# A change to a kernel

A Trainium2 kernel in Tile. Each change is traced through the code before it is run; then its result is given, and at the end why.

## The inputs

From the reference program:

~~~python
D_MODEL = 1024
BATCH = 1
SEQ = 256
DEPTH = 2
MLA_HEADS = 8
MLA_Q_RANK = 256
MLA_KV_RANK = 128
MLA_NOPE = 64
MLA_ROPE = 32
MLA_V = 64
MOBA_HEADS = 8
MOBA_HEAD_DIM = 64
MOBA_BLOCK = 256
MOBA_TOPK = 3
MOBA_Q_CHUNK = 32
RET_HEADS = 4
RET_QK_DIM = 64
RET_V_DIM = 128
RET_CHUNK = 128
RET_THETA = 10000.0
ROPE_THETA = 500000.0
PARTIAL_ROPE_DIV = 4
ATTN_Q_BLOCK = 128
D_FF = 4 * D_MODEL
NORM_EPS = 1e-6
GN_EPS = 1e-5
NEG_INF = -1e30
MOBA_W = MOBA_HEADS * MOBA_HEAD_DIM
RET_QK_W = RET_HEADS * RET_QK_DIM
RET_V_W = RET_HEADS * RET_V_DIM
MLA_OUT_W = MLA_HEADS * MLA_V
IN_SPLIT_SIZES = (MLA_Q_RANK, MLA_KV_RANK, MLA_ROPE,
                  MOBA_W, MOBA_W, MOBA_W,
                  RET_QK_W, RET_QK_W, RET_V_W, RET_V_W,
                  D_MODEL, D_MODEL, D_MODEL)
IN_COLS = sum(IN_SPLIT_SIZES)
IN_SPLIT_IDX = tuple(int(i) for i in np.cumsum(IN_SPLIT_SIZES)[:-1])
GRID_W = 64
PLE_DIM = 256
EPS = 1e-6
GLA_HEADS = 4
GLA_DK = 128
GLA_DV = 256
def setup_inputs(seed=0):
    out = dict(first_inputs(seed))
    for name, value in second_inputs(seed + 1).items():
        if name != "x":
            out[name + "_2"] = value
    return out
def setup_inputs(seed=0):
    import zlib
    import numpy as np
    out = dict(_drawn_inputs(seed))
    spreads = {}
    factors = {'mla_q_norm': 8.0,
     'mla_kv_norm': 5.047,
     'ret_gn_w': 3.911,
     'ret_gn_b': 3.734,
     'g_q_norm_2': 8.0,
     'g_k_norm_2': 8.0}
    for name, (base, spread) in spreads.items():
        noise = np.random.default_rng([zlib.crc32(name.encode()), seed]).standard_normal(out[name].shape)
        drawn = base * np.exp(spread * noise) if base else spread * noise
        out[name] = __import__('jax').numpy.asarray(drawn.astype(out[name].dtype))
    for name, factor in factors.items():
        out[name] = (out[name] * factor).astype(out[name].dtype)
    return out
~~~

## The kernel

This version passes the check below. Parts that the changes do not touch are left out, as marked.

~~~python
import math
import numpy as np
import concourse.bass as bass
import concourse.tile as tile
from concourse import mybir
F32 = mybir.dt.float32
F32R = mybir.dt.float32r
BF16 = mybir.dt.bfloat16
I32 = mybir.dt.int32
AF = mybir.ActivationFunctionType
ALU = mybir.AluOpType
AX = mybir.AxisListType
P = 128
D = 1024
NT = 2
SEQ = 256
EPS = 1e-6
RS = -0.5 * D**0.5
GN_EPS = 1e-5
NB = dict(wst=4, whi=16, wlo=16, F=10, A=8, N=6, row=3, aT=5, half=2)
NEG = -1e30
FFN = 2816
# ... lines 23 to 42 left out
NCONST = _off
def _constants():
# ... lines 45 to 55 left out
    def tables(dim, theta):
        e = (np.arange(0, dim, 2, dtype=f) / f(dim)).astype(f)
        inv = f(1.0) / np.power(np.float64(theta), e.astype(np.float64)).astype(f)
        ang = np.arange(SEQ, dtype=f)[:, None] * inv[None, :]
        return np.cos(ang), np.sin(ang)
# ... lines 61 to 88 left out
        self.feed, self.key, self.w, self.K, self.cols, self.k0, self.per = feed, key, w, K, cols, k0, per
        self.width = sum(n for _, n in cols)
# ... lines 91 to 103 left out
        self.chunk, self.f, self.K = chunk, f, chunk.K
# ... lines 105 to 109 left out
class _Feed:
# ... lines 111 to 121 left out
    def load_next(self):
        if self.to_load:
            c, k = self.to_load.pop()
            self.loaded.append(self.net.load(c.w, c.k0 + k, min(c.per, c.K - k), c.cols))
# ... lines 126 to 134 left out
    def pump(self):
        if self.to_split and self.free >= 2:
            self.split_next()
    def settle(self):
        self.free, self.freed = self.free + self.freed, 0
class _Net:
# ... lines 141 to 147 left out
        self.sp = pool("small")
        self.ps = pool("psum", space=bass.MemoryType.PSUM)
# ... lines 150 to 155 left out
    def nm(self, s):
        self.n += 1
        return f"{self.part}_{s}_{self.n}"
    def page(self, shape, dt=F32, name="pg"):
        tag = name if name in NB else self.stream
        return self.ap.tile(shape, dt, tag=tag, name=self.nm(name), bufs=NB[tag])
    def small(self, shape, name="sm"):
        return self.sp.tile(shape, F32, tag="sm" + self.stream, name=self.nm(name), bufs=16)
    def acc(self, name="acc"):
        return self.ps.tile([P, 512], F32, tag="acc", name=self.nm(name), bufs=3)
    def psum(self, tag, shape=(P, 512)):
        return self.ps.tile(list(shape), F32, tag=tag, name=self.nm(tag), bufs={"s": 2, "tr": 2, "o": 1}[tag])
    def load(self, w, k0, nk, cols):
        w3 = w.rearrange("(k p) n -> p k n", p=P)
        st = self.wp.tile([P, nk, sum(n for _, n in cols)], F32, tag="wst", name=self.nm("wst"), bufs=NB["wst"])
        o = 0
        for c0, n in cols:
# ... lines 173 to 182 left out
    def behind(self, ins):
        traced = self.tc.nc.cur_bb.bb.instructions
        end = len(traced)
# ... lines 186 to 192 stand in the diff
            end = start
    def split_w(self, st):
        nc, was = self.nc, self.stream
        self.stream = "W"
        nk, width = st.shape[1:]
        pieces = [(slice(k, k + max(1, nk // 2)), slice(0, width)) for k in range(0, nk, max(1, nk // 2))]
        if width > 512:
            pieces = [(slice(0, 1), slice(c, c + 512)) for c in range(0, width, 512)]
        ops = [[] for _ in range(nk)]
        for ks, cs in pieces:
            x = st[:, ks, cs]
# ... lines 204 to 211 left out
    def chunk(self, w, K, cols, k0=0):
        return self.feed.take((w.tensor.name, w.offset, K, tuple(cols), k0))
    def mm(self, ps, lhs, ws, start=True, stop=True, piece=0):
        nc = self.nc
        n = len(lhs)
        for k in range(n):
            xh, xl = lhs[k]
            wh, wl = ws[k][piece]
            nc.tensor.matmul(ps, xh, wh, start=start and k == 0, stop=False)
            nc.tensor.matmul(ps, xh, wl, start=False, stop=False)
            nc.tensor.matmul(ps, xl, wh, start=False, stop=stop and k == n - 1)
            ws.read(k)
            if k % 2 or n == 1:
                self.feed.pump()
        self.feed.settle()
    def chunk_w(self, w, K, c0, width=256, k0=0):
# ... lines 228 to 240 left out
    def sum_w(self, y, ps, scale=1.0):
# ... lines 242 to 250 left out
    def split_T(self, src, hl, t, scale=1.0):
        nc = self.nc
        o = 0
        for hi, lo in hl:
            m = hi.shape[1]
            tr = self.psum("tr")
            for j in range(m):
                nc.tensor.transpose(tr[:, j * P : (j + 1) * P], src[:, o + j * P : o + (j + 1) * P], self.ident)
            o += m * P
            x = tr[:, : m * P].rearrange("p (k i) -> p k i", k=m)
            nc.scalar.activation(hi[:, :, t], x, AF.Copy, scale=scale)
            if scale == 1.0:
                nc.vector.tensor_tensor(lo[:, :, t], x, hi[:, :, t].bitcast(F32), op=ALU.subtract)
            else:
                nc.vector.scalar_tensor_tensor(lo[:, :, t], x, scale, hi[:, :, t].bitcast(F32), op0=ALU.mult, op1=ALU.subtract)
    def aT(self, nk=8):
        res = []
        for k in range(0, nk, 4):
            m = min(4, nk - k)
            x = self.ap.tile([P, m, 2, NT, P], F32R, tag="aT", name=self.nm("aT"), bufs=NB["aT"])
            res.append(_Parts(x))
        return res
# ... lines 273 to 286 stand in the diff
        nc.gpsimd.tensor_tensor(r0, m, self.mhalf[:, :n], op=ALU.pow)
        b = self.small([P, n])
        if n == 1:
            nc.vector.scalar_tensor_tensor(b, r0, m, r0, op0=ALU.mult, op1=ALU.mult)
        else:
            nc.vector.tensor_tensor(b, r0, r0, op=ALU.mult)
            nc.vector.tensor_tensor(b, b, m, op=ALU.mult)
        r = self.small([P, n])
        nc.vector.scalar_tensor_tensor(r, b, -3.0, r0, op0=ALU.add, op1=ALU.mult)
        return r
    def mean_eps(self, ss, width):
        n = ss.shape[-1]
        m = self.small([P, n])
        self.nc.gpsimd.tensor_scalar(m, ss, 1.0 / width, EPS, op0=ALU.mult, op1=ALU.add)
        return m
    def square(self, x, acc):
        n = x.shape[-1]
        j = self.ap.tile([P, 512], BF16, tag="junk", name=self.nm("junk"), bufs=1)
        self.nc.scalar.activation(j[:, :n], x, AF.Square, accum_out=acc)
    def sumsq(self, halves, eps=EPS):
        ss = self.small([P, 2])
        for i, x in enumerate(halves):
            self.square(x, ss[:, i : i + 1])
        m = self.small([P, 1])
        self.nc.vector.tensor_scalar(m, ss[:, 0:1], ss[:, 1:2], D * eps, op0=ALU.add, op1=ALU.add)
# ... lines 312 to 326 stand in the diff
            if rows:
                r = self.rstd(self.halves(x))
            for n in range(2):
# ... lines 330 to 340 stand in the diff
            self.part, self.stream = part, stream
            next(gen, None)
            self.part, self.stream = was
        return run
    def later(self, f, *args):
# ... lines 346 to 362 stand in the diff
        for t in range(NT):
            nk = t + 1
            per = 4 // nk
            rs = self.small([P, 8])
            o = self.psum("o")
            pts = []
            for h0 in range(0, 8, per):
                s = self.psum("s")
# ... lines 371 to 382 left out
                p3 = p.rearrange("p (h k) -> p h k", h=per)
# ... lines 384 to 389 left out
                self.copy(pt.rearrange("p a b -> p (a b)"), tr)
                for j in range(per):
                    for kt in range(nk):
                        nc.tensor.matmul(o[:, (h0 + j) * 64 : (h0 + j + 1) * 64], pt[:, j * nk + kt], v_of(kt, h0 + j), start=kt == 0, stop=kt == nk - 1)
            ri = self.small([P, 8])
# ... lines 395 to 398 left out
        return outs
    def branch_ks(self, outs):
        hl = self.aT(4)
# ... lines 402 to 408 stand in the diff
            wg = self.chunk(w_gate, 8, [(g0 + n * 512, 512)])
            ths = []
            for t in range(NT):
# ... lines 412 to 418 stand in the diff
            for t in range(NT):
                pb = self.acc()
                self.mm(pb, ok[t], wb)
                late()
                late = lambda: None
                step2()
                th = ths[t]
                if first:
                    m = self.page([P, 512])
                    merged.append(m)
                    nc.vector.scalar_tensor_tensor(m, th, 1.0, pb, op0=ALU.add, op1=ALU.mult)
                else:
                    m = merged[n * NT + t]
                    nc.vector.scalar_tensor_tensor(th, th, 1.0, pb, op0=ALU.add, op1=ALU.mult)
                    nc.vector.tensor_tensor(m, m, th, op=ALU.add)
                if last is not None:
                    late = self.later(self.split_T, m, last[n : n + 1], t, 0.5)
        return late
    def split(self, x, hi, lo, scale=1.0):
        nc = self.nc
        x4 = x.rearrange("p (k t i) -> p k t i", t=NT, i=P)
        nc.scalar.activation(hi, x4, AF.Copy, scale=scale)
        if scale == 1.0:
            nc.vector.tensor_tensor(lo, x4, hi.bitcast(F32), op=ALU.subtract)
        else:
            nc.vector.scalar_tensor_tensor(lo, x4, scale, hi.bitcast(F32), op0=ALU.mult, op1=ALU.subtract)
    def setup(self, consts):
        nc = self.nc
        self.mhalf = self.cp.tile([P, 16], F32, name="mhalf")
        nc.gpsimd.memset(self.mhalf, -0.5)
# ... lines 449 to 462 stand in the diff
            s = slice(h * 512, h * 512 + 512)
            self.nc.sync.dma_start(self.X[t][:, s], self.a["x"][0, t * P : (t + 1) * P, s])
    def tables(self):
# ... lines 466 to 472 stand in the diff
        self.neg_b = self.cp.tile([P, P], BF16, name="neg_b")
        nc.vector.tensor_copy(self.neg_b, self.cst["neg"])
    def block_consts(self, block, first, last):
        if block == self.block:
            return
# ... lines 478 to 484 stand in the diff
        w = c.shape[-1] // 2
        return c[:, t * w : (t + 1) * w]
    def weights1(self, l):
        a = self.a
        w_in, x = a["w_in"][l], lambda w, c0, n=512, K=8: (w, K, [(c0, n)], 0, 2, NT)
        yield x(w_in, 0, 416)
        yield x(w_in, 416)
        for h0 in (0, 4):
            yield x(a["mla_w_q_up"][l], h0 * 96, 384, 2)
        yield a["mla_w_kv_up"][l], 1, [(0, 1024)], 0, 1, 2 * NT
        for c0 in (928, 1440, 1952, 2464, 2976):
            yield x(w_in, c0)
        for c0, wb in ((3488, "w_branch_mla"), (4512, "w_branch_moba"), (5536, "w_branch_ret")):
            for n in range(2):
                yield x(w_in, c0 + n * 512)
                yield x(a[wb][l], n * 512, K=4)
        for n in range(2):
            yield x(a["w_out"][l], n * 512)
        up, dn = a["w_mlp_up"][l], lambda c: (a["w_mlp_down"][l], 4, [(0, 1024)], c * 4, 1, 2 * NT)
        yield x(up, 0)
        for c in range(1, 8):
            for i in range(2):
                yield up, 8, [(c * 512 + i * 256, 256)], 0, 4, 2
            if c < 7:
                yield dn(c - 1)
        yield dn(6)
        yield dn(7)
    def weights2(self, l):
        a = self.a
        w_in, x = a["w_in_2"][l], lambda w, c0, n=512, K=8: (w, K, [(c0, n)], 0, 2, NT)
# ... lines 515 to 521 left out
        for c0 in (2048, 2560, 4128, 3104, 3616):
            yield x(w_in, c0)
        for c0, wb in ((4640, "w_o_gla_2"), (5664, "w_o_attn_2")):
# ... lines 525 to 533 left out
        for c in range(2, NC):
            yield f(up, c * 256)
            yield f(up, FFN + c * 256)
            if c < NC - 1:
                yield dn(c - 2)
        for c in range(NC - 3, NC):
            yield dn(c)
        for n in range(2):
            yield x(a["w_ple_proj_2"][l], n * 512, K=2)
        for n in range(2):
            yield x(a["w_ple_gate_2"][l], n * 512)
    def layer1(self, l, hl, after, second=lambda: None):
        nc, a = self.nc, self.a
        w_in = a["w_in"][l]
# ... lines 548 to 608 stand in the diff
                self.copy(k[:, :, :64], p3[:, :, :64], "s")
                nc.vector.tensor_copy(k[:, :, 64:], kpe[t][:, None, :].to_broadcast([P, 4, 32]))
                if n == 0:
                    v = self.page([P, 8, 64])
                    v_sb[t].append(v)
                self.copy(v[:, n * 4 : n * 4 + 4], p3[:, :, 64:], "v")
                k_sb[t].append(k)
        self.part, self.stream = "mobain", "F"
        for i in (1, 2):
            w = self.chunk(w_in, 8, [(416 + i * 512, 512)])
            for t in range(NT):
                moba_in(i, t, w)
        self.part, self.stream = "mla", "A"
        def heads_T(src):
            out = []
            for quad in src:
                tr = self.psum("tr")
                for j in range(4):
                    nc.tensor.transpose(tr[:96, j * P : (j + 1) * P], quad[:, j], self.ident)
                T = self.page([96, 4, P])
                self.copy(T.rearrange("p a b -> p (a b)"), tr[:96])
# ... lines 630 to 633 left out
        o = self.soft_causal(
# ... lines 635 to 638 left out
            "mla",
        )
        o_mla = self.branch_ks(o)
        self.part, self.stream = "retin", "F"
        self.block_consts("1", "decay", "decay")
        gnw = self.bcast(a["ret_gn_w"], l, 512)
        gnb = self.bcast(a["ret_gn_b"], l, 512)
        rqk, rv = [], []
        w = self.chunk(w_in, 8, [(1952, 512)])
        for t in range(NT):
# ... lines 649 to 662 stand in the diff
        for t in range(NT):
# ... lines 664 to 670 stand in the diff
        def parity_T(src):
            tr = self.psum("tr")
            n = src.shape[-1] // P
            for j in range(n):
                nc.tensor.transpose(tr[:, j * P : (j + 1) * P], src[:, j * P : (j + 1) * P], self.ident)
            return tr
        def padded(tr, c0, n):
# ... lines 678 to 681 left out
            self.copy(E[:64].rearrange("p a b -> p (a b)"), tr[:64, c0 : c0 + n * P], "s")
# ... lines 683 to 685 left out
        for t in range(NT):
            tr = parity_T(mo[0][t].rearrange("p h d -> p (h d)"))
            T = self.page([P, 4, P])
# ... lines 689 to 698 left out
        o_moba = self.branch_ks(o)
        def retention(hl):
            rqT, rkT = [], []
            for t in range(NT):
                tr = parity_T(rqk[t])
                T = self.page([P, 2, P])
# ... lines 705 to 709 left out
            for h in range(4):
# ... lines 711 to 713 left out
                pg = self.page([P, 384])
# ... lines 715 to 720 left out
            for t in range(NT):
# ... lines 722 to 729 left out
                mv = self.small([P, 4, 2])
                for h in range(4):
                    st = self.small([P, 6])
                    nc.vector.bn_stats(st, o[:, h * P : (h + 1) * P])
                    nc.vector.bn_aggr(mv[:, h], st)
                m = self.small([P, 4])
                nc.gpsimd.tensor_scalar(m, mv[:, :, 1], GN_EPS, None, op0=ALU.add)
                r = self.rsqrt(m, 4)
                y = self.page([P, 512])
                for h in range(4):
                    sl = slice(h * P, (h + 1) * P)
# ... lines 741 to 747 stand in the diff
                self.split_T(outs[t], hl, t)
                yield
        hl = self.aT(4)
        o_ret = [self.ks(hl, t) for t in range(NT)]
# ... lines 752 to 762 stand in the diff
        ws = [self.chunk(a["w_out"][l], 8, [(n * 512, 512)]) for n in range(2)]
        r2 = []
        for t in range(NT):
            for n in range(2):
                ps = self.acc()
                self.mm(ps, mk[t], ws[n])
                if (t, n) == (0, 0):
                    late()
                s = slice(n * 512, n * 512 + 512)
                nc.vector.tensor_tensor(self.X[t][:, s], self.X[t][:, s], ps, op=ALU.add)
            fill(t)
            m = self.sumsq(self.halves(self.X[t]))
# ... lines 775 to 779 left out
        xk = [self.ks(hl, t) for t in range(NT)]
        xw = self.kw(hl)
        w_up, w_dn = a["w_mlp_up"][l], a["w_mlp_down"][l]
        dn = [[self.acc(), self.acc()], [self.acc(), self.psum("o")]]
        NC = 8
        def relu2(ps):
            y = self.page([P, 512])
            nc.scalar.activation(y, ps, AF.Relu)
            nc.vector.scalar_tensor_tensor(y, ps, 0.0, y, op0=ALU.max, op1=ALU.mult)
            return y
        def up_s(cs):
            ws = [self.chunk(w_up, 8, [(c * 512, 512)]) for c in cs]
            hls = [self.aT(4) for c in cs]
            for t in range(NT):
# ... lines 794 to 800 stand in the diff
            hi, lo = hl[0]
            for i in range(2):
                w = self.chunk_w(w_up, 8, c * 512 + i * 256)
                y = self.page([P, 512])
# ... lines 805 to 810 stand in the diff
            return hl
        def down(cs, hls, done=None):
            ws = [self.chunk(w_dn, 4, [(0, 1024)], k0=c * 4) for c in cs]
            for t in range(NT):
                for n in range(2):
                    for c, hl, w in zip(cs, hls, ws):
                        self.mm(dn[t][n], self.ks(hl, t), w, start=c == 0, stop=c == NC - 1, piece=n)
                if done:
                    done(t)
        def done(t):
            for n in range(2):
# ... lines 822 to 827 stand in the diff
            if c < NC - 1:
                down([c - 1], [hls.pop(c - 1)])
        down([NC - 2, NC - 1], [hls[NC - 2], hls[NC - 1]], done)
    def final_norm(self, g, t):
        x = self.X[t]
        r = self.small([P, 1])
        self.nc.gpsimd.tensor_scalar(r, self.rstd(self.halves(x)), RS, None, op0=ALU.mult)
        for n in range(2):
            s = slice(n * 512, n * 512 + 512)
            self.nc.vector.scalar_tensor_tensor(x[:, s], x[:, s], r, g[:, s], op0=ALU.mult, op1=ALU.mult)
    def add_normed(self, t, halves, g, eps=EPS):
# ... lines 839 to 841 left out
        for n in range(2):
            y = self.page([P, 512])
            nc.vector.scalar_tensor_tensor(y, halves[n], RS, g[:, n * 512 : n * 512 + 512], op0=ALU.mult, op1=ALU.mult)
            ys.append(y)
        for n in range(2):
            s = slice(n * 512, n * 512 + 512)
            nc.vector.scalar_tensor_tensor(self.X[t][:, s], ys[n], r, self.X[t][:, s], op0=ALU.mult, op1=ALU.add)
    def layer2(self, l, hl, after, second=lambda: None):
        nc, a = self.nc, self.a
        w_in = a["w_in_2"][l]
        self.part, self.stream = "norm2", "N"
        if not self.cst:
            self.tables()
# ... lines 855 to 861 stand in the diff
        for d in range(2):
            w = self.page([P, 512], name="row")
# ... lines 864 to 867 left out
        raT = self.ap.tile([P, SEQ], F32, tag="raT", name=self.nm("raT"), bufs=1)
        nc.gpsimd.memset(raT, 0.0)
        nc.gpsimd.memset(raT[32:33], 1.0)
        xk = [self.ks(hl, t) for t in range(NT)]
# ... lines 872 to 875 left out
        ws = [self.chunk(w_in, 8, [(1024 + n * 512, 512)]) for n in range(2)]
        for t, n in ((0, 0), (0, 1), (1, 0), (1, 1)):
# ... lines 878 to 885 left out
            pg = self.page([P, 512])
# ... lines 887 to 901 left out
        one = self.small([P, 1])
# ... lines 903 to 911 left out
        for hp in range(2):
            for i in range(2):
                w = self.chunk_w(w_in, 8, i * 512 + hp * 256)
                pg = self.page([P, 512])
# ... lines 916 to 921 left out
        for hp in range(2):
            qf, kf = qks[hp]
            qd, ki, km, q2, k2 = [], [], [], [], []
            for d in range(2):
# ... lines 926 to 928 left out
                if d == 0:
                    nc.vector.tensor_tensor_scan(cf, self.cst["scan"], y, 0.0, ALU.mult, ALU.add)
                    last = cum[:, :, 63:64]
                else:
                    nc.vector.tensor_tensor_scan(cf[:, ::-1], self.cst["scan"], y[:, ::-1], 0.0, ALU.mult, ALU.add)
                    last = cum[:, :, 0:1]
# ... lines 935 to 994 left out
        for n in range(2):
            w = self.chunk(w_in, 8, [(2048 + n * 512, 512)])
            for t in range(NT):
                ps = self.acc()
                self.mm(ps, xk[t], w)
                pg = self.page([P, 512])
                nc.scalar.activation(pg, ps, AF.Tanh, scale=0.5)
                nc.vector.scalar_tensor_tensor(pg, pg, 1.0, ps, op0=ALU.add, op1=ALU.mult)
                p3 = pg.rearrange("p (h d) -> p h d", h=2)
                nc.vector.scalar_tensor_tensor(p3, p3, -0.25, ggla[:, None, :].to_broadcast([P, 2, 256]), op0=ALU.mult, op1=ALU.mult)
                sg[t].append(pg)
        def gla_out(hl):
            for t in range(NT):
                for hp in range(2):
# ... lines 1009 to 1013 left out
                    ss = self.small([P, 2])
# ... lines 1015 to 1023 left out
        hl = self.aT()
# ... lines 1025 to 1030 left out
        for i in range(2):
# ... lines 1032 to 1034 left out
            neg = self.ap.tile([P, 128], F32, tag="neg", name=self.nm("neg"), bufs=1)
            nc.vector.tensor_scalar(neg, gn, -1.0, None, op0=ALU.mult)
            CS = self.ap.tile([P, 2, 2, 128], F32, tag="axial", name=self.nm("axial"), bufs=2)
# ... lines 1038 to 1044 left out
        def axial(x, heads, t, tab):
# ... lines 1046 to 1050 left out
            b4 = b.rearrange("p h (a u d) -> p h a u d", a=2, u=2)
# ... lines 1052 to 1058 left out
        late = lambda: None
        av = []
        for t in range(NT):
# ... lines 1062 to 1065 left out
            ss = self.small([P, 2])
# ... lines 1067 to 1076 left out
            late = self.later(lambda y, hi, lo: self.split_T(y, [(hi, lo)], 0), axial(kn, 2, t, tabs[1]).rearrange("p h d -> p (h d)"), *(x[:, :, t] for x in akT))
        qT, rq = [[], []], [[], []]
# ... lines 1079 to 1137 left out
        for n in range(2):
            w = self.chunk(w_in, 8, [(3104 + n * 512, 512)])
            for t in range(NT):
# ... lines 1141 to 1144 left out
                ss = self.small([P, 4])
# ... lines 1146 to 1151 left out
                T = [(self.page([P, 4, 1, P], F32R), self.page([P, 4, 1, P], F32R))]
                late = self.later(self.split_T, y.rearrange("p h d -> p (h d)"), T, 0)
                qT[n].append(self.ks(T, 0))
        self.part, self.stream = "gatea", "N"
        def step():
            late()
            attn()
        merged = []
# ... lines 1160 to 1162 left out
        hl = self.aT()
        late = self.gated(w_in, 5664, xk, a["w_o_attn_2"][l], aT, merged, False, hl)
# ... lines 1165 to 1167 left out
        hl, fill = self.norm_of(a["g_ffn_pre_2"], l)
        ws = [self.chunk(a["w_out_2"][l], 8, [(n * 512, 512)]) for n in range(2)]
        for t in range(NT):
            pss = []
            for n in range(2):
                ps = self.acc()
                self.mm(ps, mk[t], ws[n])
                if (t, n) == (0, 0):
                    late()
                pss.append(ps)
            self.add_normed(t, pss, g)
            fill(t)
        self.part, self.stream = "ffn", "N"
# ... lines 1181 to 1187 stand in the diff
        xk = [self.ks(hl, t) for t in range(NT)]
        xw = self.kw(hl)
        w_up, w_dn = a["w_ffn_in_2"][l], a["w_ffn_out_2"][l]
        dn = [[self.acc(), self.acc()], [self.acc(), self.psum("o")]]
        NC = FFN // 256
        def swiglu(y, gate, up):
            nc.scalar.activation(y, gate, AF.Tanh, scale=0.5)
            nc.vector.scalar_tensor_tensor(y, y, 1.0, gate, op0=ALU.add, op1=ALU.mult)
            nc.vector.scalar_tensor_tensor(y, y, 0.5, up, op0=ALU.mult, op1=ALU.mult)
        def up_s(cs):
            ws = [self.chunk(w_up, 8, [(c * 256, 256), (FFN + c * 256, 256)]) for c in cs]
            hls = [self.aT(2) for c in cs]
            for t in range(NT):
                for hl, w in zip(hls, ws):
                    ps = self.psum("s")
# ... lines 1203 to 1209 stand in the diff
            wg = self.chunk_w(w_up, 8, c * 256)
            wu = self.chunk_w(w_up, 8, FFN + c * 256)
            y = self.page([P, 512])
            g = self.page([P, 512])
            u = self.page([P, 512])
            for f in range(2):
# ... lines 1216 to 1221 stand in the diff
            return hl
        def down(cs, hls, done=None):
            ws = [self.chunk(w_dn, 2, [(0, 1024)], k0=c * 2) for c in cs]
            for t in range(NT):
                for n in range(2):
                    for c, hl, w in zip(cs, hls, ws):
# ... lines 1228 to 1233 stand in the diff
            hls[c] = up_w(c)
            if c - 2 < NC - tail:
                down([c - 2], [hls.pop(c - 2)])
        g = self.bcast(a["g_ffn_post_2"], l, D)
        hx = self.aT()
        emb = [[], []]
        def project():
            for n in range(2):
                w = self.chunk(a["w_ple_proj_2"][l], 2, [(n * 512, 512)])
                for t in range(NT):
                    ps = self.psum("s")
                    self.mm(ps, pk[t], w)
# ... lines 1246 to 1258 left out
        ws = [self.chunk(a["w_ple_gate_2"][l], 8, [(n * 512, 512)]) for n in range(2)]
        for t in range(NT):
            for n in range(2):
                ps = self.acc()
                self.mm(ps, hk[t], ws[n])
                th = self.page([P, 512])
                nc.scalar.activation(th, ps, AF.Tanh, scale=0.5)
                nc.vector.scalar_tensor_tensor(emb[t][n], th, 1.0, emb[t][n], op0=ALU.add, op1=ALU.mult)
            self.add_normed(t, emb[t], g2, eps=4 * EPS)
            after(t)
def net(tc, out, consts, blocks="1122", **a):
    from contextlib import ExitStack
    with ExitStack() as ctx:
        n = _Net(tc, ctx, a)
        n.setup(consts)
        n.warm_up()
# ... lines 1275 to 1304 stand in the diff
                    made["next"][1](t)
                else:
                    for h in range(2):
                        s = slice(h * 512, h * 512 + 512)
                        tc.nc.sync.dma_start(out[0, t * P : (t + 1) * P, s], n.X[t][:, s])
            l = seen[b]
            seen[b] += 1
            (n.layer1 if b == "1" else n.layer2)(l, hl, after, *([second] if i == 0 else []))
            if nxt:
                hl = made["next"][0]
# ... lines 1315 to 1321 left out
def kernel(**inputs):
# ... lines 1323 to 1326 left out
    for name in _INS:
        v = np.ascontiguousarray(inputs[name])
        arrays[f"in_{name}_dram"] = v
        args[name] = nc.dram_tensor(f"in_{name}_dram", v.shape, mybir.dt.from_np(v.dtype), kind="ExternalInput").ap()
    arrays["in_consts_dram"] = _constants()
    consts = nc.dram_tensor("in_consts_dram", (P, NCONST), F32, kind="ExternalInput").ap()
# ... lines 1333 to 1337 left out
~~~

## The check

Each version is built for the chip and then run in the instruction-level simulator with its race detector on. The run must end, and the outputs must be finite and agree with the reference within bounds. A version can fail by a data race, a semaphore race, a deadlock, NaN or inf, wrong values, a read of memory that it has not written, or a refusal by the build. The simulator fills memory that was never written with NaN and refuses most reads of bytes that still belong to an earlier tile. Tile gives a tile its slot at its first write; tiles of one tag take their slots in the order in which the code first writes them, while other ready work may be reordered; a deadlock over slots is found when the kernel is built. The race detector takes semaphore waits and drains, with what follows from them, as order. Queue order serves between TensorE's matmuls and transposes, except in the row-tile case below; on another engine it does not order a compute instruction's write after an earlier compute instruction's read, whatever the distance. It also counts as data races, when nothing orders them, two engines on one PSUM bank and 32-partition quadrant, reads included; two matmuls from different row tiles of one tiling mode into one bank and quadrant; and two Pool instructions in which different Q7 cores both read or both write the same 16 partitions, the cores being counted from each operand's start partition. A wait on an engine's compute instruction covers its earlier compute instructions. Most reads of SBUF or PSUM bytes last written under another tensor's name are refused, padding included.

## Change 1, to the kernel above

~~~diff
--- before.py
+++ after.py
@@ -186,7 +186,7 @@
         for start, stream in reversed(self.marks):
             if stream in "NF":
                 for i in reversed(traced[start:end]):
-                    if i.engine == ins.ins.engine:
+                    if i.engine == ins.ins.engine and i.name != ins.ins.name:
                         dep = mybir.DependencyInfo(mybir.DependencyClass.NoSync, mybir.DependencyReason.DATA)
                         self.tc.add_manual_dep(ins.ins, i.name, dep, reason="weights")
                         return
@@ -273,14 +273,14 @@
     @staticmethod
     def ks(hl, t):
         return [(hi[:, j, t], lo[:, j, t]) for hi, lo in hl for j in range(hi.shape[1])]
-    def copy(self, out, in_, eng=None):
+    def copy(self, out, in_, eng=None, scale=1.0):
         if eng is None:
             self.flip ^= 1
             eng = "v" if self.flip else "s"
         if eng == "v":
             self.nc.vector.tensor_copy(out, in_)
         else:
-            self.nc.scalar.activation(out, in_, AF.Copy)
+            self.nc.scalar.activation(out, in_, AF.Copy, scale=scale)
     def rsqrt(self, m, n):
         nc = self.nc
         r0 = self.small([P, n])
@@ -312,15 +312,19 @@
         return m
     def rstd(self, halves, eps=EPS):
         return self.rsqrt(self.sumsq(halves, eps), 1)
-    def bcast(self, ap2, row, width):
+    def fetch(self, out, in_, queued=True):
+        ins = self.q.dma_start(out, in_)
+        if queued:
+            self.behind(ins)
+    def bcast(self, ap2, row, width, queued=True):
         g = self.ap.tile([P, width], F32, tag="g", name=self.nm("g"), bufs=2) if width == D else self.page([P, width], name="row")
-        self.q.dma_start(g, bass.AP(tensor=ap2.tensor, offset=ap2.offset + row * width, ap=[[0, P], [1, width]]))
+        self.fetch(g, bass.AP(tensor=ap2.tensor, offset=ap2.offset + row * width, ap=[[0, P], [1, width]]), queued)
         return g
     def halves(self, x):
         return [x[:, :512], x[:, 512:]]
-    def norm_of(self, ap2, row, rows=True):
+    def norm_of(self, ap2, row, rows=True, first=False, queued=True):
         nc = self.nc
-        g = self.bcast(ap2, row, D)
+        g = self.spread(ap2, row) if first else self.halves(self.bcast(ap2, row, D, queued))
         hl = self.aT()
         def fill(t):
             x = self.X[t]
@@ -330,11 +334,33 @@
                 y = self.page([P, 512])
                 s = slice(n * 512, n * 512 + 512)
                 if rows:
-                    nc.vector.scalar_tensor_tensor(y, x[:, s], r, g[:, s], op0=ALU.mult, op1=ALU.mult)
+                    nc.vector.scalar_tensor_tensor(y, x[:, s], r, g[n], op0=ALU.mult, op1=ALU.mult)
                 else:
-                    nc.vector.tensor_tensor(y, x[:, s], g[:, s], op=ALU.mult)
+                    nc.vector.tensor_tensor(y, x[:, s], g[n], op=ALU.mult)
                 self.split_T(y, hl[n : n + 1], t, RS if rows else 1.0)
         return hl, fill
+    def spread(self, ap2, row):
+        nc = self.nc
+        one = self.ap.tile([1, P], F32, tag="neg", name=self.nm("one"), bufs=1)
+        nc.gpsimd.memset(one, 1.0)
+        res = []
+        for n in range(2):
+            s = slice(n * 512, n * 512 + 512)
+            g = self.page([1, 512], name="row")
+            nc.scalar.dma_start(g, ap2[row : row + 1, s])
+            ps = self.psum("s")
+            nc.tensor.matmul(ps, one, g, start=True, stop=True)
+            res.append(ps)
+        return res
+    def row_factors(self, t):
+        nc = self.nc
+        x = self.sp.tile([P, 3], F32, tag="rows", name=self.nm("rows"), bufs=2)
+        m, r, r2 = x[:, 0:1], x[:, 1:2], x[:, 2:3]
+        nc.gpsimd.tensor_scalar(m, self.sumsq(self.halves(self.X[t])), 1.0 / D, None, op0=ALU.mult)
+        q = self.rsqrt(m, 1)
+        nc.gpsimd.tensor_scalar(r, q, -0.5, None, op0=ALU.mult)
+        nc.gpsimd.tensor_scalar(r2, q, -0.25, None, op0=ALU.mult)
+        return m, r, r2
     def steps(self, part, stream, gen):
         def run():
             was = self.part, self.stream
@@ -346,17 +372,23 @@
         def g():
             yield f(*args)
         return self.steps(self.part, self.stream, g())
-    def rope(self, out, x, c, s, h, w):
+    def rope(self, out, x, tab, h, w):
         nc = self.nc
         half = w // 2
+        c, s = tab
         cb = c[:, None, :].to_broadcast([P, h, w])
         sb = s[:, None, :].rearrange("p a (u d) -> p a u d", u=2).to_broadcast([P, h, 2, half])
         a = self.page([P, h, w])
         b = self.page([P, h, w])
+        xs = x.rearrange("p h (u d) -> p h u d", u=2)[:, :, ::-1, :]
+        b4 = b.rearrange("p h (u d) -> p h u d", u=2)
         nc.vector.tensor_tensor(a, x, cb, op=ALU.mult)
-        xs = x.rearrange("p h (u d) -> p h u d", u=2)[:, :, ::-1, :]
-        nc.vector.tensor_tensor(b.rearrange("p h (u d) -> p h u d", u=2), xs, sb, op=ALU.mult)
+        nc.vector.tensor_tensor(b4, xs, sb, op=ALU.mult)
         nc.vector.tensor_tensor(out, a, b, op=ALU.add)
+    def scaled(self, x, c, s, r):
+        for i, y in enumerate((c, s)):
+            self.nc.gpsimd.tensor_scalar(x[:, i], y, r, None, op0=ALU.mult)
+        return x[:, 0], x[:, 1]
     def soft_causal(self, q_of, k_of, v_of, scale, name):
         nc = self.nc
         outs = []
@@ -402,7 +434,7 @@
         for t in range(NT):
             self.split_T(outs[t], hl, t)
         return [self.ks(hl, t) for t in range(NT)]
-    def gated(self, w_gate, g0, xk, w_b, ok, merged, first, last=None, step=lambda: None, step2=lambda: None):
+    def gated(self, w_gate, g0, xk, w_b, ok, merged, first, last=None, step=lambda: None, step2=lambda: None, half=(0.5, 0.5)):
         nc = self.nc
         late = lambda: None
         for n in range(2):
@@ -412,7 +444,7 @@
                 pg = self.acc()
                 self.mm(pg, xk[t], wg)
                 th = self.page([P, 512])
-                nc.scalar.activation(th, pg, AF.Tanh, scale=0.5)
+                nc.scalar.activation(th, pg, AF.Tanh, scale=half[t])
                 ths.append(th)
                 step()
             wb = self.chunk(w_b, len(ok[0]), [(n * 512, 512)])
@@ -449,14 +481,16 @@
         self.X = [self.cp.tile([P, D], F32, name=f"X{t}") for t in range(NT)]
         self.load_x(0)
         self.ident = self.cp.tile([P, P], F32, name="ident")
-        nc.scalar.dma_start(self.ident, consts[:, :P])
         self.consts = consts
         self.cst = {}
     def warm_up(self):
-        z = self.ap.tile([P, 512], BF16, tag="junk", name=self.nm("zeros"), bufs=1)
+        self.nc.scalar.dma_start(self.ident, self.consts[:, :P])
+        z = self.page([P, 512], BF16, name="row")
         self.nc.vector.memset(z, 0.0)
+        j = self.small([P, 1])
+        self.nc.scalar.activation(j, z[:, :1], AF.Square)
         ps = self.psum("o")
-        for i in range(18):
+        for i in range(14):
             self.nc.tensor.matmul(ps, z[:, :P], z, start=True, stop=True)
     def load_x(self, t):
         for h in range(2):
@@ -466,7 +500,7 @@
         nc = self.nc
         o0, o1 = _C["neg"][0], _C["decay"][0]
         c = self.cp.tile([P, o1 - o0], F32, name="consts")
-        nc.sync.dma_start(c, self.consts[:, o0:o1])
+        self.fetch(c, self.consts[:, o0:o1])
         self.cst = {n: c[:, o - o0 : o - o0 + w] for n, (o, w) in _C.items() if o0 <= o < o1}
         self.ident_b = self.cp.tile([P, P], BF16, name="ident_b")
         nc.vector.tensor_copy(self.ident_b, self.ident)
@@ -478,7 +512,7 @@
         self.block = block
         o0, o1 = _C[first][0], _C[last][0] + _C[last][1]
         c = self.cp.tile([P, o1 - o0], F32, tag="blk", name=self.nm("blk"), bufs=1)
-        self.q.dma_start(c, self.consts[:, o0:o1])
+        self.fetch(c, self.consts[:, o0:o1])
         self.cst.update({n: c[:, o - o0 : o - o0 + w] for n, (o, w) in _C.items() if o0 <= o < o1})
     def tab(self, name, t):
         c = self.cst[name]
@@ -548,61 +582,82 @@
         xk = [self.ks(hl, t) for t in range(NT)]
         xw = self.kw(hl)
         self.part, self.stream = "mlain", "F"
+        w = self.chunk(w_in, 8, [(0, 416)])
+        wq = self.chunk(w_in, 8, [(416, 512)])
         second()
-        w = self.chunk(w_in, 8, [(0, 416)])
+        if not self.cst:
+            self.tables()
+        gq = self.page([P, 512], name="row")
+        for ap2, o, w_ in ((a["mla_q_norm"], 0, 256), (a["mla_kv_norm"], 256, 128)):
+            self.fetch(gq[:, o : o + w_], bass.AP(tensor=ap2.tensor, offset=ap2.offset + l * w_, ap=[[0, P], [1, w_]]))
+        self.rows = [self.row_factors(t) for t in range(NT)]
+        rr = [r[1] for r in self.rows]
+        half = [r[2] for r in self.rows]
+        rt = [self.ap.tile([P, 512], F32, tag="axial", name=self.nm("rt"), bufs=2) for t in range(NT)]
+        def tab(name, t):
+            o, n = {"mla": (0, 32), "moba": (64, 16), "ret": (128, 64)}[name]
+            x = rt[t][:, o : o + 2 * n].rearrange("p (i d) -> p i d", i=2)
+            return self.scaled(x, self.tab(name + "_c", t), self.tab(name + "_s", t), rr[t])
         mo = [[], [], []]
+        lat, kpe = [[], []], []
+        lates = []
+        def latent(t):
+            ps = self.acc()
+            self.mm(ps[:, :416], xk[t], w)
+            ss = self.small([P, 2])
+            self.square(ps[:, :256], ss[:, 0:1])
+            self.square(ps[:, 256:384], ss[:, 1:2])
+            e = self.small([P, 1])
+            nc.gpsimd.tensor_scalar(e, self.rows[t][0], EPS, None, op0=ALU.mult)
+            m = self.small([P, 2])
+            nc.gpsimd.tensor_scalar(m[:, 0:1], ss[:, 0:1], 1.0 / 256, e, op0=ALU.mult, op1=ALU.add)
+            nc.gpsimd.tensor_scalar(m[:, 1:2], ss[:, 1:2], 1.0 / 128, e, op0=ALU.mult, op1=ALU.add)
+            f = self.rsqrt(m, 2)
+            y = self.page([P, 384])
+            nc.vector.scalar_tensor_tensor(y[:, :256], ps[:, :256], f[:, 0:1], gq[:, :256], op0=ALU.mult, op1=ALU.mult)
+            nc.vector.scalar_tensor_tensor(y[:, 256:], ps[:, 256:384], f[:, 1:2], gq[:, 256:384], op0=ALU.mult, op1=ALU.mult)
+            kp = self.ap.tile([P, 32], F32, tag="kpe", name=self.nm("kpe"), bufs=2)
+            self.rope(kp[:, None, :], ps[:, None, 384:416], tab("mla", t), 1, 32)
+            kpe.append(kp)
+            def turn():
+                hl = [(self.page([P, 3, 1, P], F32R), self.page([P, 3, 1, P], F32R))]
+                self.split_T(y, hl, 0, -0.5)
+                lat[t] += self.ks(hl, 0)
+            lates.append(self.later(turn))
         def moba_in(i, t, w):
             ps = self.acc()
             self.mm(ps, xk[t], w)
             pg = self.page([P, 8, 64])
             p3 = ps.rearrange("p (h d) -> p h d", h=8)
             if i < 2:
-                self.copy(pg[:, :, 16:], p3[:, :, 16:], "s")
-                self.rope(pg[:, :, :16], p3[:, :, :16], self.tab("moba_c", t), self.tab("moba_s", t), 8, 16)
+                self.copy(pg[:, :, 16:], p3[:, :, 16:], "s", rr[t])
+                self.rope(pg[:, :, :16], p3[:, :, :16], mtab[t], 8, 16)
             else:
-                self.copy(pg, p3, "s")
+                self.copy(pg, p3, "s", rr[t])
             mo[i].append(pg)
-        wq = self.chunk(w_in, 8, [(416, 512)])
-        if not self.cst:
-            self.tables()
-        gq = self.page([P, 512], name="row")
-        for ap2, o, w_ in ((a["mla_q_norm"], 0, 256), (a["mla_kv_norm"], 256, 128)):
-            self.q.dma_start(gq[:, o : o + w_], bass.AP(tensor=ap2.tensor, offset=ap2.offset + l * w_, ap=[[0, P], [1, w_]]))
-        lat, kpe = [], []
         for t in range(NT):
-            ps = self.acc()
-            self.mm(ps[:, :416], xk[t], w)
-            ss = self.small([P, 2])
-            self.square(ps[:, :256], ss[:, 0:1])
-            self.square(ps[:, 256:384], ss[:, 1:2])
-            rq = self.rsqrt(self.mean_eps(ss[:, 0:1], 256), 1)
-            rkv = self.rsqrt(self.mean_eps(ss[:, 1:2], 128), 1)
-            y = self.page([P, 384])
-            nc.vector.scalar_tensor_tensor(y[:, :256], ps[:, :256], rq, gq[:, :256], op0=ALU.mult, op1=ALU.mult)
-            nc.vector.scalar_tensor_tensor(y[:, 256:], ps[:, 256:384], rkv, gq[:, 256:384], op0=ALU.mult, op1=ALU.mult)
-            kp = self.ap.tile([P, 32], F32, tag="kpe", name=self.nm("kpe"), bufs=2)
-            self.rope(kp[:, None, :], ps[:, None, 384:416], self.tab("mla_c", t), self.tab("mla_s", t), 1, 32)
-            kpe.append(kp)
-            hl = [(self.page([P, 3, 1, P], F32R), self.page([P, 3, 1, P], F32R))]
-            self.split_T(y, hl, 0, -0.5)
-            lat.append(self.ks(hl, 0))
+            latent(t)
+        mtab = [tab("moba", t) for t in range(NT)]
+        for t in range(NT):
             moba_in(0, t, wq)
+            lates.pop(0)()
         q_sb = [[], []]
-        for h0, nh in ((0, 4), (4, 4)):
-            w = self.chunk(a["mla_w_q_up"][l], 2, [(h0 * 96, nh * 96)])
-            for t in range(NT):
-                ps = self.acc()
+        nh = 4
+        ws = [self.chunk(a["mla_w_q_up"][l], 2, [(h * 96, nh * 96)]) for h in (0, 4)]
+        for t in range(NT):
+            for i, w in enumerate(ws):
+                ps = self.psum("s") if i else self.acc()
                 self.mm(ps[:, : nh * 96], lat[t][:2], w)
                 q = self.page([P, nh, 96])
                 p3 = ps[:, : nh * 96].rearrange("p (h d) -> p h d", h=nh)
                 self.copy(q[:, :, :64], p3[:, :, :64], "s")
-                self.rope(q[:, :, 64:], p3[:, :, 64:], self.tab("mla_c", t), self.tab("mla_s", t), nh, 32)
+                self.rope(q[:, :, 64:], p3[:, :, 64:], (self.tab("mla_c", t), self.tab("mla_s", t)), nh, 32)
                 q_sb[t].append(q)
         w = self.chunk(a["mla_w_kv_up"][l], 1, [(0, 1024)], k0=0)
         k_sb, v_sb = [[], []], [[], []]
         for t in range(NT):
             for n in range(2):
-                ps = self.acc()
+                ps = self.psum("s") if n else self.acc()
                 self.mm(ps, lat[t][2:], w, piece=n)
                 p3 = ps.rearrange("p (h d) -> p h d", h=4)
                 k = self.page([P, 4, 96])
@@ -649,14 +704,14 @@
             ps = self.acc()
             self.mm(ps, xk[t], w)
             pg = self.page([P, 8, 64])
-            self.rope(pg, ps.rearrange("p (h d) -> p h d", h=8), self.tab("ret_c", t), self.tab("ret_s", t), 8, 64)
+            self.rope(pg, ps.rearrange("p (h d) -> p h d", h=8), tab("ret", t), 8, 64)
             rqk.append(pg.rearrange("p h d -> p (h d)"))
         w = self.chunk(w_in, 8, [(2464, 512)])
         for t in range(NT):
             ps = self.acc()
             self.mm(ps, xk[t], w)
             pg = self.page([P, 512])
-            self.copy(pg, ps, "s")
+            self.copy(pg, ps, "s", rr[t])
             rv.append(pg)
         w = self.chunk(w_in, 8, [(2976, 512)])
         sgr = []
@@ -664,7 +719,7 @@
             ps = self.acc()
             self.mm(ps, xk[t], w)
             th = self.page([P, 512])
-            nc.scalar.activation(th, ps, AF.Tanh, scale=0.5)
+            nc.scalar.activation(th, ps, AF.Tanh, scale=half[t])
             nc.vector.scalar_tensor_tensor(th, th, 1.0, ps, op0=ALU.add, op1=ALU.mult)
             sgr.append(th)
         self.part, self.stream = "moba", "A"
@@ -741,7 +796,7 @@
                     nc.vector.tensor_scalar(y[:, sl], o[:, sl], mv[:, h, 0:1], r[:, h : h + 1], op0=ALU.subtract, op1=ALU.mult)
                 nc.vector.tensor_tensor(y, y, gnw, op=ALU.mult)
                 nc.vector.scalar_tensor_tensor(y, y, -0.5, gnb, op0=ALU.mult, op1=ALU.add)
-                nc.vector.scalar_tensor_tensor(y, y, 0.5, sgr[t], op0=ALU.mult, op1=ALU.mult)
+                nc.vector.scalar_tensor_tensor(y, y, half[t], sgr[t], op0=ALU.mult, op1=ALU.mult)
                 outs.append(y)
                 yield
             for t in range(NT):
@@ -752,11 +807,11 @@
         step = self.steps("ret", "A", retention(hl))
         self.part, self.stream = "gate1", "N"
         merged = []
-        self.gated(w_in, 3488, xk, a["w_branch_mla"][l], o_mla, merged, True, step=step)
+        self.gated(w_in, 3488, xk, a["w_branch_mla"][l], o_mla, merged, True, step=step, half=half)
         self.part, self.stream = "gate2", "N"
-        self.gated(w_in, 4512, xk, a["w_branch_moba"][l], o_moba, merged, False, step=step)
+        self.gated(w_in, 4512, xk, a["w_branch_moba"][l], o_moba, merged, False, step=step, half=half)
         hl = self.aT()
-        late = self.gated(w_in, 5536, xk, a["w_branch_ret"][l], o_ret, merged, False, hl)
+        late = self.gated(w_in, 5536, xk, a["w_branch_ret"][l], o_ret, merged, False, hl, half=half)
         self.part, self.stream = "out1", "N"
         mk = [self.ks(hl, t) for t in range(NT)]
         hl, fill = self.norm_of(a["mlp_norm"], l, rows=False)
@@ -794,7 +849,11 @@
                 for hl, w in zip(hls, ws):
                     ps = self.psum("s")
                     self.mm(ps, xk[t], w)
-                    self.split_T(relu2(ps), hl, t)
+                    turn = self.later(self.split_T, relu2(ps), hl, t)
+                    if t:
+                        lates.append(turn)
+                    else:
+                        turn()
             return hls
         def up_w(c):
             hl = self.aT(4)
@@ -805,6 +864,8 @@
                 for f in range(2):
                     ps = self.psum(("s", "tr")[f])
                     self.mm_w(ps, w[f], xw)
+                    while lates:
+                        lates.pop(0)()
                     self.sum_w(y[:, f * SEQ : (f + 1) * SEQ], ps)
                 nc.vector.scalar_tensor_tensor(y, y, 0.0, y, op0=ALU.max, op1=ALU.mult)
                 self.split(y, hi[:, i * 2 : i * 2 + 2], lo[:, i * 2 : i * 2 + 2])
@@ -822,6 +883,7 @@
                 s = slice(n * 512, n * 512 + 512)
                 nc.vector.scalar_tensor_tensor(self.X[t][:, s], dn[t][n], r2[t], self.X[t][:, s], op0=ALU.mult, op1=ALU.add)
             after(t)
+        lates = []
         hls = dict(enumerate(up_s([0])))
         for c in range(1, NC):
             hls[c] = up_w(c)
@@ -855,7 +917,7 @@
         self.block_consts("2", "upper", "ax_s")
         gains = self.page([P, 512], name="row")
         for ap2, o, w in ((a["g_gla_out_2"], 0, 256), (a["g_q_norm_2"], 256, 128), (a["g_k_norm_2"], 384, 128)):
-            self.q.dma_start(gains[:, o : o + w], bass.AP(tensor=ap2.tensor, offset=ap2.offset + l * w, ap=[[0, P], [1, w]]))
+            self.fetch(gains[:, o : o + w], bass.AP(tensor=ap2.tensor, offset=ap2.offset + l * w, ap=[[0, P], [1, w]]))
         ggla = gains[:, :256]
         gqk = gains[:, 256:].rearrange("p (i d) -> p i d", i=2)
         wa = []
@@ -1181,7 +1243,7 @@
         pk = []
         for t in range(NT):
             p = self.page([P, 256], name="F")
-            self.q.dma_start(p, a["p_2"][l, 0, t * P : (t + 1) * P, :])
+            self.fetch(p, a["p_2"][l, 0, t * P : (t + 1) * P, :])
             phl = [(self.page([P, 2, 1, P], F32R, name="F"), self.page([P, 2, 1, P], F32R, name="F"))]
             self.split_T(p, phl, 0)
             pk.append(self.ks(phl, 0))
@@ -1203,7 +1265,9 @@
                     self.mm(ps, xk[t], w)
                     y = self.page([P, 256])
                     swiglu(y, ps[:, :256], ps[:, 256:])
-                    self.split_T(y, hl, t)
+                    lates.append(self.later(self.split_T, y, hl, t))
+                    if len(lates) > 1:
+                        lates.pop(0)()
             return hls
         def up_w(c):
             hl = self.aT(2)
@@ -1216,6 +1280,8 @@
                 for z, w, tag in ((g, wg[f], "s"), (u, wu[f], "tr")):
                     ps = self.psum(tag)
                     self.mm_w(ps, w, xw)
+                    while lates:
+                        lates.pop(0)()
                     self.sum_w(z[:, f * SEQ : (f + 1) * SEQ], ps)
             swiglu(y, g, u)
             self.split(y, *hl[0])
@@ -1228,6 +1294,7 @@
                         self.mm(dn[t][n], self.ks(hl, t), w, start=c == 0, stop=c == NC - 1, piece=n)
                 if done:
                     done(t)
+        lates = []
         hls = dict(enumerate(up_s([0, 1])))
         tail = 3
         for c in range(2, NC):
@@ -1275,30 +1342,32 @@
         seen = {"1": 0, "2": 0}
         pre = {"1": a["attn_norm"], "2": a["g_mix_pre_2"]}
         n.part = "norm1"
-        hl, fill = n.norm_of(pre[blocks[0]], 0)
+        hl, fill = n.norm_of(pre[blocks[0]], 0, blocks[0] == "2", True)
         specs, at = [], dict(seen)
         for b in blocks:
             specs += (n.weights1 if b == "1" else n.weights2)(at[b])
             at[b] += 1
         n.feed = _Feed(n, specs)
-        for i in range(NB["wst"]):
+        n.feed.load_next()
+        n.load_x(1)
+        for i in range(1, NB["wst"]):
             n.feed.load_next()
-        with tc.high_priority():
-            fill(0)
+        fill(0)
         def second():
-            n.load_x(1)
-            for i in range(NB["wst"]):
+            for i in range(2):
                 n.feed.pump()
             fill(1)
+            for i in range(2):
+                n.feed.pump()
         for i, b in enumerate(blocks):
             nxt = blocks[i + 1 : i + 2]
             made = {}
             def after(t):
                 if t == 0:
                     if b == "1" and nxt == "2":
-                        made["final"] = n.bcast(a["final_norm"], 0, D)
+                        made["final"] = n.bcast(a["final_norm"], 0, D, False)
                     if nxt:
-                        made["next"] = n.norm_of(pre[nxt], seen[nxt])
+                        made["next"] = n.norm_of(pre[nxt], seen[nxt], nxt == "2", queued=False)
                 if "final" in made:
                     n.final_norm(made["final"], t)
                 if nxt:
~~~

### Trace

**1. The diff in order.**
- `behind`: the scan now skips the instruction's own name.
- `copy`: gains `scale`.
- `fetch`: new; a DMA on `self.q`, then `behind`. `bcast` and `norm_of` pass `queued`.
- `norm_of`: takes the gain as two halves. `spread` makes them with a K=1 matmul into two "s" banks (tags "neg", "row").
- `row_factors`: tag "rows", [P,3], bufs 2.
- `rope` takes a pair. `scaled` is new.
- `gated`: `half=`.
- `warm_up`: `z` moves from "junk" to "row", one Square is added, and there are 14 matmuls.
- `tables`, `block_consts`, `gains`, `p_2`: use `fetch`.
- Layer 1: the input is no longer row-normalised, `rt` uses tag "axial", latent turns are delayed, and q/kv use "s" banks.
- `half[t]` in the gates and in retention.
- FFNs: turns are delayed through `lates`.
- `net`: `rows` true only for block 2, changed prologue order.

**2. `behind`.** `self.behind(ins)` runs after the DMA is traced, so without the new test the scan could return the DMA itself. `i.name != ins.ins.name` excludes it, so the edge goes to an earlier instruction of the same engine. Can the edge close a slot cycle? The retin fetches `gnw`, `gnb` and "blk" are traced before the `rqk`, `rv` and `sgr` pages, the last of which need F slots freed by later moba work. The fetches therefore wait on earlier F work only, and the mla attention that frees F slots is traced before them and needs none of them. No cycle shows. The `after` fetches pass `queued=False`.

**3. `spread`.** `one` [1,128] is memset and `g` [1,512] is loaded before the matmul reads them. K=1, M=128, N=512 gives 2 KiB, one bank. Both operands are F32. "s" has 2 bufs and both stay held until `fill(1)`. Does anything claim "s" in between? `fill` uses "tr", warm-up uses "o", and `second()` runs before `latent`, which uses "acc". The first later "s" is q's `i=1`, after `fill(1)`. In `tensor_tensor(y, x[:, s], g[n])` only one input is in PSUM, which the Trainium skill's PSUM page permits for VectorE (two would read the second as zeros). `DVE` reading "s" while PE writes "tr" touches different banks.

**4. "row", bufs 3.** First writes are `z`, `g0`, `g1`, then `gq`. `z` is released after its 14 matmuls and the Square, so `gq` gets a slot. "neg" has one buf: `one` ends with the second matmul, and layer 2 writes it much later. `z[:, :1]` is written by the memset. `j` is never read. Nothing remains open here.

**5. Algebra of `row_factors`.** `sumsq` returns ss + D·eps, and times 1/D that is m = mean + eps. `rsqrt` gives (r0²·m − 3)·r0 ≈ −2/√m. Times −0.5 is r = 1/√m, and times −0.25 is r/2. Previously the input was scaled by `RS` on a factor formed from the sum: −0.5·√D·(−2/√(D·m)) = 1/√m. The two agree.

**6. Each layer 1 consumer must carry r once.**
- Latent: the norm of r·ps is ps/√(ss/256 + eps/r²), and eps/r² = eps·m = `e`. `m[:, 0:1]` adds exactly `e`, and likewise for 128. `f` is −2 times the factor, and `split_T(y, hl, 0, -0.5)` cancels it. q then uses unscaled tables, correctly.
- `kpe`: scaled tables.
- Moba: `copy(..., rr[t])` for columns 16 on, `mtab` for the first 16.
- Ret: `tab("ret", t)` for qk, `rr[t]` for v.
- Gate of ret: tanh(r/2·ps), plus 1, times ps, and finally times `half[t]` = r/2. That matches 0.5·r.
- Three `gated` calls: tanh only, all pass `half=half`.

No consumer in the printed lines is missed. A second layer 1 gets `rows` false from `nxt == "2"` and computes fresh rows. Layer 2 gets `rows` true, with scale `RS`.

**7. X at `row_factors`.** X[t] is final from `done(t)` or the load, and out1 changes it only afterwards. The factors live in "rows", two tiles per layer, so the 16-deep "smF" ring need not hold them. The second layer 1 reuses them after the last `half[t]` reader.

**8. `rt`.** It has 512 columns. mla uses 0–63, moba 64–95, ret 128–255. Each `scaled` writes c and s before `rope` reads them. Layer 2's CS tile is also 2·2·128 = 512 floats, so "axial" does not grow, and the layers do not overlap in need. Pool writes and DVE reads are SBUF only, in 128 partitions.

**9. Operand legality.** `tensor_scalar` on Pool takes an immediate and the pointer `e`, all SBUF. ACTIVATE computes func(scale·in + bias), and the scale may be a [128,1] operand, which covers `rr[t]` and `half[t]`. `scalar_tensor_tensor(y, y, half[t], sgr[t])` is SBUF throughout.

**10. F slots, 10.** First pages, after the two of `fill(1)` in the first layer 1: y0,a,b; y1,a,b; pg0,a,b; hi0,lo0; pg1,a,b; hi1,lo1. At the second moba rope y1, pg0, hi0, lo0, pg1, a and b are live: 7. At q: pg0, pg1 and four latent pages are 6, plus q, a, b = 9. The next q,a,b would make 10. The third q with temporaries would make 11. Is that a deadlock? `heads_T` needs only q, a "tr" bank and an A page, and may run ahead. The new order, t outside, still completes the first q page of t=0 before the third, so a release exists. Lines 630 to 633, which fix the call order, are left out; both quads of one t are consumed in the order now written.

**11. Weight order.** The specs give 0, 416, q 0, q 4, kv, and the `chunk` calls take exactly that order. w and wq fill 8+8 = 16 "whi" slots. `latent` closes over `w` and runs before the later rebinding. `fill(1)` needs no "whi" slot, so the latents and `moba_in` can free them. `pump` is guarded by `self.free >= 2`.

**12. q and kv banks.** i=0 and n=0 take "acc", the others "s". Each bank is read by ACT and DVE; Tile serialises same-bank pairs.

**13. Delayed turns.** Layer 1: t=1's split waits in `lates`, and `up_w(1)` runs it after filling "s" with f=0 and before taking "tr" for f=1. `down([0])` comes after `up_w(1)`, so `hls[0]` is complete. Layer 2: the four turns append; three are popped in order and the last is popped in `up_w(2)` while g holds "s", before u takes "tr". `down([0])` comes after it. First writes of "aT" stay hl0, hl1, then the next. `lates` is bound before either `up_s` call. Middle and last trips find the list empty.

**14. Prologue.** `ident` is now loaded in `warm_up`, before any transpose. X[1] is loaded before `second()`. `n.stream` at `warm_up` is set in left-out lines; `n.part = "norm1"` alone before `norm_of` implies it already exists.

**15. Weighing.** No printed line gives a fault. The riskiest new access is `fill(1)` reading the two "s" banks held over the feed's takes; it closes because `second()` precedes every other "s" allocation. The slot cycle that `behind` edges could form is the remaining uncertainty. A pass is the forecast.

Verdict before the run: it passes the check (chance of passing: 77 in 100).

### Result

The version passed the check.

## Why change 1 passed

A near version deadlocked:

~~~text
DeadlockException: Deadlock detected!
Tile norm2_raT_3729_14275 (needed by I-14276, InstMemset from kernel.py::932) is waiting for a slot of tag 'raT' of pool 'acts' (bufs=1); all of that tag's slots are held by norm2_raT_2351_9131.
Tile mlain_pg_178_634 (needed by I-636, InstTensorTensor from kernel.py::386) is waiting for a slot of tag 'F' of pool 'acts' (bufs=10); all of that tag's slots are held by mlain_pg_129_455, mlain_pg_132_462, mlain_pg_133_463, mlain_pg_136_495, mlain_pg_139_502, mlain_pg_140_503, mlain_pg_163_575, mlain_pg_167_607, mlain_pg_176_631, mlain_pg_177_633.
[cut]
~~~

From that version to this one:

~~~diff
--- before.py
+++ after.py
@@ -524,9 +524,8 @@
         yield x(w_in, 0, 416)
         yield x(w_in, 416)
-        yield x(w_in, 928)
         for h0 in (0, 4):
             yield x(a["mla_w_q_up"][l], h0 * 96, 384, 2)
         yield a["mla_w_kv_up"][l], 1, [(0, 1024)], 0, 1, 2 * NT
-        for c0 in (1440, 1952, 2464, 2976):
+        for c0 in (928, 1440, 1952, 2464, 2976):
             yield x(w_in, c0)
         for c0, wb in ((3488, "w_branch_mla"), (4512, "w_branch_moba"), (5536, "w_branch_ret")):
@@ -585,5 +584,5 @@
         self.part, self.stream = "mlain", "F"
         w = self.chunk(w_in, 8, [(0, 416)])
-        wm = [self.chunk(w_in, 8, [(416 + i * 512, 512)]) for i in range(2)]
+        wq = self.chunk(w_in, 8, [(416, 512)])
         second()
         if not self.cst:
@@ -641,13 +640,12 @@
         mtab = [tab("moba", t) for t in range(NT)]
         for t in range(NT):
-            moba_in(0, t, wm[0])
+            moba_in(0, t, wq)
             lates.pop(0)()
+        q_sb = [[], []]
+        nh = 4
+        ws = [self.chunk(a["mla_w_q_up"][l], 2, [(h * 96, nh * 96)]) for h in (0, 4)]
         for t in range(NT):
-            moba_in(1, t, wm[1])
-        q_sb = [[], []]
-        for h0, nh in ((0, 4), (4, 4)):
-            w = self.chunk(a["mla_w_q_up"][l], 2, [(h0 * 96, nh * 96)])
-            for t in range(NT):
-                ps = self.psum("s") if t else self.acc()
+            for i, w in enumerate(ws):
+                ps = self.psum("s") if i else self.acc()
                 self.mm(ps[:, : nh * 96], lat[t][:2], w)
                 q = self.page([P, nh, 96])
@@ -672,7 +670,8 @@
                 k_sb[t].append(k)
         self.part, self.stream = "mobain", "F"
-        w = self.chunk(w_in, 8, [(1440, 512)])
-        for t in range(NT):
-            moba_in(2, t, w)
+        for i in (1, 2):
+            w = self.chunk(w_in, 8, [(416 + i * 512, 512)])
+            for t in range(NT):
+                moba_in(i, t, w)
         self.part, self.stream = "mla", "A"
         def heads_T(src):
~~~

The tight place is tag "F", with `F=10` slots. In this version the first q page meets six live pages: `pg` from `moba_in(0, t, wq)` for two t, and two hi/lo pairs in `lat`. The pairs stay because the kv matmul reads `lat[t][2:]`. With q and rope's `a` and `b` that makes 9, and the next q makes 10. The third makes 11, so a slot must first come free: one earlier q can be transposed by `heads_T` into an A page. That is traced later but is ready.

The near version ran `moba_in(1, t, wm[1])` before the q loop, leaving 4 + 4 = 8 live pages. The ten holders in the message fit exactly: eight older pages, then `mlain_pg_176` and `mlain_pg_177` (likely q and `a`), while `mlain_pg_178`, for I-636, is `b`, the eleventh. The first q could not finish its rope, so no q could be transposed and no slot came back. The `raT` line likely only shows later work stuck behind it.

Moving i=1 into `for i in (1, 2):` after kv, with column 928 moved in `weights1`, keeps this from happening. The deciding rule, slots given at first write in code order within a tag, is the checker's as stated; the count comes from the code.

On a chip. No chip run of this version is shown, and a pass in the simulator leaves that open.

The trace in hindsight. The forecast was right. Step 10 decided it: its 7, 6, 9, 10 and 11 all recount correctly, and it names the release by `heads_T`. Its closing claim, "both quads of one t are consumed in the order now written", rests on left-out lines, as does step 14 on the stream at warm-up. Step 15 ranks `fill(1)` and the `behind` edges as the risks, although the near version failed on the F ring of step 10. The pass settles both the third-q release and the doubt about a cycle through the `behind` edges, for this build.

To carry over. When a change moves page-producing work ahead of a loop that needs temporaries from the same tag, count the pages still live plus one full trip's output and temporaries against the tag's slots, and name the ready work that frees a slot when the count exceeds them.
